# A change to a kernel

A Trainium2 kernel in raw Bass. Each change is traced through the code before it is run; then its result is given, and at the end why.

## The inputs

From the reference program:

~~~python
D_MODEL = 1024
BATCH = 1
SEQ = 256
DEPTH = 2
CTX_LEN = 256
GRID_W = 64
HEAD_DIM = 64
N_GROUPS = 4
GROUP_W = D_MODEL // N_GROUPS
MIX_W = N_GROUPS * GROUP_W
HEADS_PER_GROUP = GROUP_W // HEAD_DIM
CHUNK = 128
DIFF_D = HEAD_DIM // 2
NA_ROWS = 8
NA_COLS = 16
NA_QCOLS = 16
NA_KCOLS = 32
N_EXPERTS = 16
EXPERT_FF = D_MODEL
CAPACITY_FACTOR = 2
ROPE_BASE = 10000.0
EPS = 1e-6
DIFF_Q_BLOCK = 128
A_END = 2 * GROUP_W
B_END = A_END + GROUP_W
C_END = B_END + 3 * GROUP_W
IN_W = C_END + 3 * GROUP_W
N_MIXERS = 2
N_LRU_LAYERS = (DEPTH + 1) // 2
N_POOL_LAYERS = DEPTH // 2
D_FF = 11 * D_MODEL // 4
D_RNN = 5 * D_MODEL // 4
LRU_HEADS = 16
LRU_HEAD_DIM = D_RNN // LRU_HEADS
CONV_WIDTH = 4
LRU_C = 8.0
POOL_WINDOWS = (2, 4, 8, 16)
POOL_GROUPS = len(POOL_WINDOWS)
POOL_GROUP_DIM = D_MODEL // POOL_GROUPS
PLE_DIM = 256
RMS_EPS = 1e-6
_drawn_inputs = setup_inputs
def setup_inputs(seed=0):
    out = dict(first_inputs(seed))
    for name, value in second_inputs(seed + 1).items():
        if name != "x":
            out[name + "_2"] = value
    return out
def setup_inputs(seed=0):
    import zlib
    import numpy as np
    out = dict(_drawn_inputs(seed))
    spreads = {}
    factors = {'norm1_g': 5.895,
     'norm2_g': 5.801,
     'head_out_g': 4.436,
     'sgu_b': 199.858,
     'diff_qn_g': 8.0,
     'diff_kn_g': 8.0,
     'diff_lambda': 3.467,
     'na_qn_g': 8.0,
     'na_kn_g': 8.0,
     'na_rpb': 8.0,
     'lru_conv_b_2': 167.872,
     'lru_b_a_2': 200.0,
     'lru_b_x_2': 200.0,
     'pool_b_2': 56.217,
     'ple_norm_2': 194.432,
     'ffn1_norm_2': 8.0,
     'mix_norm_2': 5.462,
     'lru_w_a_2': 41.592,
     'lru_w_x_2': 23.392,
     'lru_a_param_2': 37.936,
     'pool_scale_2': 6.268,
     'ffn2_norm_2': 8.0,
     'lru_w_in_2': 8.0,
     'lru_conv_w_2': 8.0,
     'lru_w_out_2': 8.0,
     'ple_w_gate_2': 2.841}
    for name, (base, spread) in spreads.items():
        noise = np.random.default_rng([zlib.crc32(name.encode()), seed]).standard_normal(out[name].shape)
        drawn = base * np.exp(spread * noise) if base else spread * noise
        out[name] = jnp.asarray(drawn.astype(out[name].dtype))
    for name, factor in factors.items():
        out[name] = (out[name] * factor).astype(out[name].dtype)
    return out
~~~

## The kernel

This version passes the check below. Parts that the changes do not touch are left out, as marked.

~~~python
from contextlib import ExitStack
import math
import numpy as np
import concourse.bass as bass
from concourse import mybir
F32 = mybir.dt.float32
F32R = mybir.dt.float32r
BF16 = mybir.dt.bfloat16
ALU = mybir.AluOpType
ACT = mybir.ActivationFunctionType
AX = mybir.AxisListType.X
P = 128
D = 1024
KT = D // P
N = 256
LAYERS = 2
POOL_NORM, LAST_NORM = 2 * LAYERS + 4 + 1, 2 * LAYERS + 4 * LAYERS
EPS = 1e-6
HEADS, HEAD = 4, 64
# ... lines 20 to 23 left out
EXPERTS = 16
CAP = 2 * N // EXPERTS
D_FF = 11 * D // 4
FT = D_FF // P
PAIRED = FT // 2
# ... lines 29 to 32 left out
PLE_TILES = ((6, 7), (0, 2), (2, 4), (4, 6), (7, 8))
# ... lines 34 to 39 left out
SLOT = 4096
# ... lines 41 to 47 left out
CONST = {"ident": P, "slot_row": CAP, "slot_col": 1, "band_c": P // DIFF, "band_d": P // HEAD, "cos": 4 * DIFF, "sin": 4 * DIFF}
# ... lines 49 to 52 left out
    at = 0
    for key, width in parts.items():
# ... lines 55 to 58 left out
EARLY_PLE = 5
# ... lines 60 to 70 left out
COUNTS = {
# ... lines 72 to 75 left out
    "fourier_uv": 4, "uv_ready": 4, "fourier_done": 4, "fourier_read": 2,
    "c_bands": 16, "d_bands": 16, "c_scores": 32, "c_max": 32, "c_exp": 32, "c_weights": 16, "c_turned": 16, "c_wt": 16, "c_pv": 16, "c_out": 4,
# ... lines 78 to 86 stand in the diff
SETUP = {"memsets": 1, "expand": 2, "lru_abs": 3, "lru_rate": 4}
def before(name, layer):
    return COUNTS[name] * layer
LAST_GROUP = 3 * KT
def proj_jobs(layer):
    tiles = range(4)
    own = range(4) if layer == 0 else range(2)
# ... lines 94 to 102 left out
def build(nc, dram, out_t):
    ctx = ExitStack()
    with ctx:
        def sb(name, shape, dt=F32):
            return ctx.enter_context(nc.sbuf_tensor(name, shape, dt))
        sems = {}
        def sem(name):
            if name not in sems:
                sems[name] = ctx.enter_context(nc.semaphore(name))
            return sems[name]
# ... lines 113 to 117 left out
        ring_r, ring_top_r, h_buf_r, arena_r = large(ctx, "_r", F32R)
# ... lines 119 to 126 left out
        mod = sb("mod", [P, LAYERS, 48, 2])
        gain1 = sb("gain1", [P, KT, 2])
        gain2 = sb("gain2", [P, KT, 2])
# ... lines 130 to 137 left out
        ps = ctx.enter_context(nc.psum_tensor("ps", [P, 8, 512], F32))
        def part(lo, hi):
            return arena[:, lo:hi]
# ... lines 141 to 171 left out
        h_flat = h_buf[:, :, :].rearrange("p k t -> p (k t)")
# ... lines 173 to 180 left out
        aff_t, work, slot_id, cum = (h_flat[:, a:a + N] for a in range(2048, 3072, N))
        logit_parts = h_flat[:, 3072:3584]
        h_flat_r = h_buf_r[:, :, :].rearrange("p k t -> p (k t)")
# ... lines 184 to 205 stand in the diff
        rstd2 = part(0, 256)
# ... lines 207 to 222 left out
        ident = const[:, columns(CONST, "ident")]
        slot_row = const[:, columns(CONST, "slot_row")]
# ... lines 225 to 236 left out
        tok_rstd, exp_table, one_col = small[:, 468:472], small[:, 472:473], small[:, 480:481]
# ... lines 238 to 250 stand in the diff
        norms += [(N, 1)] * (4 * LAYERS + 1)
# ... lines 252 to 309 left out
        home_of = {chunk_at[name, l] + c: (name, l, c) for name, l, c in HOMES}
# ... lines 311 to 313 left out
        last_user, at = {}, 0
# ... lines 315 to 333 left out
        def halves(n):
# ... lines 335 to 341 stand in the diff
            eng.wait_ge(slot_loaded[slot_of[n]][j], 16 * sum(loads[m] for m in same))
        def piece(n, j):
            return slice(halved[n] * j // steps_of[n], halved[n] * (j + 1) // steps_of[n])
        def halve_lead(act, n, j=None):
            for i in range(steps_of[n]) if j is None else (j,):
# ... lines 347 to 349 left out
                act.activation(halves(n)[0][:, at], slot(n)[:, at], ACT.Copy).then_inc(sem("chunk_lead"), 1)
        def halve_rest(dve, n, j=None):
            for i in range(steps_of[n]) if j is None else (j,):
# ... lines 353 to 355 left out
                dve.tensor_tensor(rest, slot(n)[:, at], lead, ALU.subtract).then_inc(sem("chunk_halved"), 1)
# ... lines 357 to 362 left out
        def _(sp):
# ... lines 364 to 374 left out
            read_to = {}
            loaded_tables = []
            def tables(n):
# ... lines 378 to 385 left out
                sp.dma_start(rel_bias, dram["rel_bias"][l]).then_inc(sem("rel_bias_loaded"), 16)
            def head_tables(l):
                if l > 0:
                    sp.wait_ge(sem("qk_ready"), 2 + before("qk_ready", l - 1))
                    sp.wait_ge(sem("sgu_done"), 1 + before("sgu_done", l - 1))
                    sp.wait_ge(sem("moe_added"), LAST_GROUP + KT + before("moe_added", l - 1))
                sp.dma_start(rows[:, :], dram["rows"][l]).then_inc(sem("rows_loaded"), 16)
                sp.dma_start(sgu_t, dram["sgu_t"][l]).then_inc(sem("rows_loaded"), 16)
            def load(n, name, width, lo=0, first=True, pieces=None):
                at = read_to.get(name, 0)
                if first and slot_free[n]:
                    sp.wait_ge(weights_used, slot_free[n])
                tables(n)
                width //= parts_of[n]
                pieces = range(parts_of[n]) if pieces is None else pieces
                read_to[name] = at + P * width * len(pieces)
                lo += width * pieces[0]
                for j in pieces:
                    src = dram[name][at:at + P * width].rearrange("(p n) -> p n", p=P)
# ... lines 405 to 422 stand in the diff
                    if chunk_at["ada", step] + j in home_of:
                        read_to["ada_w"] += P * SLOT
                    else:
# ... lines 426 to 431 stand in the diff
                for c in range(PAIRED):
                    load(n + c, "ffn_w", SLOT)
                for d in range(KT):
                    load(n + PAIRED + d, "ffn_w", FT * P)
            for l in range(LAYERS):
# ... lines 437 to 459 left out
                if l == 0:
                    for step in range(5, 6):
                        ada(step)
                for e in range(EXPERTS):
# ... lines 464 to 476 stand in the diff
                        load(chunk_at["ple_proj", 0], "ple_w", 2 * D + 2 * N)
# ... lines 478 to 497 left out
            for lo in (0, KT // 2):
                hi = lo + KT // 2
# ... lines 500 to 589 left out
        def norm_in_lead(act, i, shift, streams=range(2), tiles=range(KT)):
            for s in streams:
                for k in tiles:
                    act.wait_ge(sem("norm_scaled"), scaled_before[i] + KT * s + k + 1)
                    act.activation(in_lead[:, k, N * s:N * s + N], in_exact[:, k, N * s:N * s + N], ACT.Identity,
                                   bias=shift[:, k, s:s + 1]).then_inc(sem("norm_in_led"), 1)
# ... lines 596 to 656 left out
        def tokens_of(l, j):
            s, which, a = j // 4, j // 2 % 2, j % 2
            return (which + s) % 2, 2 * s + a, (4, 5, 6, 1, 2, 3, 1, 2)[j]
        def turned_first(l):
            return 6 if l == 0 else 4
# ... lines 662 to 673 left out
            return (2, 3) if c % 2 else (4, 5)
        def up_banks(c):
            return (0, 1) if c % 2 else (6, 7)
        Y_BANKS, MIX_BANKS = (1, 2, 0, 4, 3, 7, 1, 2), (5, 6, 1, 2, 3, 4, 5, 6)
        def column_groups(l):
            width = 512 if l == 0 else 256
            return width, width // P
        def expert_pieces(l, j, half):
            rows_, width = slice(CAP * j, CAP * j + CAP), column_groups(l)[0]
            if l == 0:
                return [(o[rows_, 512 * half:512 * half + 512], ps[CAP * (2 * half + s):CAP * (2 * half + s) + CAP, 3, :])
# ... lines 685 to 690 left out
        def _(pe):
# ... lines 692 to 702 left out
            def stay_busy(bank, times):
                one = zeros[:, :]
                four = bass.AP(one.tensor, one.offset, [list(one.ap[0]), [0, 4], list(one.ap[1])])
                for _ in range(times):
                    pe.matmul(ps[:, bank, :], one, four, start=True, stop=True, skip_group_check=True)
# ... lines 708 to 719 left out
            def ada_products(step, pieces=range(KT // 2)):
                n = chunk_at["ada", step]
                if 0 in pieces:
                    pe.wait_ge(sem("cond_ready"), 2)
                    pe.wait_ge(sem("ada_mod"), step + 1)
                for k in (2 * i + half for i in pieces for half in range(2)):
                    if k % 2 == 0:
                        chunk(n + k // 2)
                    for j in range(4):
                        at = 2048 * (k % 2) + 512 * j
                        c = n + k // 2
                        w = HOMES[home_of[c]][k % 2][:, 512 * j:512 * j + 512] if c in home_of else slot(c)[:, at:at + 512]
                        mm = pe.matmul(ps[32 * j:32 * j + 32, 7, :], cond[:, k, :], w, start=k == 0, stop=k == KT - 1)
                        if k == 0 and j == 0:
                            release(mm)
                    if k % 2:
                        mm.then_inc(weights_used, 1)
# ... lines 737 to 753 left out
            def ada_turn(step):
                pe.wait_ge(sem("ada_rows"), step + 2)
                for b in range(4):
                    mm = pe.transpose(ps[:, 7, P * b:P * b + P], ada_rows(step)[:, P * b:P * b + P], ident)
                mm.then_inc(sem("ada_turned"), 1)
# ... lines 759 to 837 left out
                    pe.wait_ge(sem("ada_mod"), 3)
# ... lines 839 to 1018 left out
                pe.wait_ge(sem("ada_mod"), 3 if l == 0 else 6)
# ... lines 1020 to 1052 left out
            def turn_tokens(l, j):
                half, t, bank = tokens_of(l, j)
                for k in range(4):
                    mm = pe.transpose(ps[:, bank, P * k:P * k + P], x_res[:, 4 * half + k, P * t:P * t + P], ident)
                mm.then_inc(sem("h_turned"), 1)
# ... lines 1058 to 1066 left out
            def route(l):
                tiles = 4 if l == 0 else 2
                streams = tiles // 2
# ... lines 1070 to 1078 left out
                for t in range(tiles):
                    mm = pe.transpose(ps[0:EXPERTS, 0, P * t:P * t + P], logit[:, EXPERTS * t:EXPERTS * t + EXPERTS], ident)
                mm.then_inc(sem("route_turned"), 1)
# ... lines 1082 to 1090 stand in the diff
                                      ident[0:rows_, 0:rows_])
# ... lines 1092 to 1144 stand in the diff
                    mm = pe.matmul(ps[:, 4 + g, :], expand[:, P * g:P * g + P],
                                   spread_rows[0:64, s, :, :].rearrange("p w t -> p (w t)"), start=True, stop=True)
                mm.then_inc(sem("spread"), 1)
# ... lines 1148 to 1153 stand in the diff
                    for s in range(streams):
                        mm = pe.matmul(ps[:, moe_bank(l, g, d), N * s:N * s + N], (o_lat, o_ctx)[s][:, P * d:P * d + P],
                                       scatter(l)[:, s, g, :], start=True, stop=True)
                    mm.then_inc(sem("moe_out"), 1)
            def expert_product(out, stationary, c, at, width, start, stop):
# ... lines 1159 to 1162 left out
                homes = HOMES[home_of[c]]
# ... lines 1164 to 1169 left out
            def experts(l):
                m = 2 * CAP if l == 0 else CAP
                streams = m // CAP
                width, blocks = column_groups(l)
                hid_t = hid_exp_t[:, 0:P * blocks].rearrange("p (b q m) -> p b q m", b=blocks, m=m)
# ... lines 1175 to 1184 stand in the diff
                            if k % 4 * parts_of[c] % 4 == 0:
                                loaded(pe, c, k % 4 // 2)
                            if k == 0 and which == 0 and e:
                                pe.wait_ge(sem("exp_silu"), e + before("exp_silu", l))
                            if k == 0 and which == 1 and e:
                                pe.wait_ge(sem("exp_hid"), e + before("exp_hid", l))
# ... lines 1191 to 1195 left out
                        if e == 0 and l == 0:
                            spread_group(l, which)
                        elif e == 0 and which:
# ... lines 1199 to 1206 stand in the diff
                    mm.then_inc(sem("exp_turned"), 1)
# ... lines 1208 to 1210 left out
                    for k in range(KT):
# ... lines 1212 to 1214 left out
                        for q in range(D // width):
                            mm = expert_product(ps[q * m:q * m + m, 3, 0:width], hid_t[:, k % blocks, k // blocks, :], c,
# ... lines 1217 to 1222 stand in the diff
            def early_ple():
                w = slot(chunk_at["ple_proj", 0])
                p = w[:, 2 * D:2 * D + 2 * N].rearrange("p (k t) -> p k t", k=2)
                loaded(pe, chunk_at["ple_proj", 0])
                pe.wait_ge(sem("moe_added"), KT + before("moe_added", 1))
# ... lines 1228 to 1235 left out
            def ffn(i, norm):
                n = chunk_at["ffn", i]
                if i == 0:
                    pe.wait_ge(sem("moe_added"), LAST_GROUP + 4 + before("moe_added", 1))
# ... lines 1240 to 1242 left out
                    pe.wait_ge(sem("ple_proj_copied"), 4)
                else:
                    pe.wait_ge(sem("norm_std"), POOL_NORM + 1)
                for c in range(PAIRED):
                    w, banks = halves(n + c), gate_banks(c) + up_banks(c)
# ... lines 1248 to 1436 left out
                    pe.wait_ge(sem("ple_proj_copied"), 4 * l + 2)
# ... lines 1438 to 1496 left out
            pe.wait_ge(sem("ple_proj_copied"), 4 * LAYERS)
# ... lines 1498 to 1505 left out
        def _(act):
            count = [0]
            def link(ins):
                count[0] += 1
                ins.then_inc(sem("act_chain"), 1)
                act.wait_ge(sem("act_chain"), count[0])
            def ada_group(step):
                act.wait_ge(weights_used, chunk_at["ada", step] + 4)
                act.activation(ada_rows(step), ps[:, 7, :], ACT.Copy).then_inc(sem("ada_rows"), 1)
# ... lines 1515 to 1567 left out
            def attention_c(l):
                todo = units(l)
                def softmax(u):
# ... lines 1571 to 1577 left out
                    for m in range(2):
                        i = 2 * u + m
                        act.wait_ge(sem("c_max"), i + 1 + before("c_max", l))
                        act.activation(expo[:, weights_at(u) + m, 0:width], ps[:, 2 * (u % 3) + m, 0:width], ACT.Exp,
                                       bias=c_max[:, i:i + 1], accum_out=c_den[:, i:i + 1]).then_inc(sem("c_exp"), 1)
# ... lines 1583 to 1653 left out
            def y_std(l, piece):
# ... lines 1655 to 1658 left out
                act.activation(ss, ss, ACT.Sqrt, bias=eps_col[:, 0:1], scale=1.0 / HEAD).then_inc(sem("y_std"), 1)
            def lead_of_y(l, tiles_):
                for k in tiles_:
                    act.wait_ge(sem("y_turned"), k + 1 + before("y_turned", l))
                    width = 2 * N if l == 0 else N
                    act.activation(out_lead[:, k, 0:width], ps[:, Y_BANKS[k], 0:width], ACT.Copy,
                                   scale=head_gain(l)[:, k:k + 1]).then_inc(sem("y_t"), 1)
            def route(l):
# ... lines 1667 to 1672 left out
                act.activation(logit[:, 0:EXPERTS * tiles], logit[:, 0:EXPERTS * tiles], ACT.Exp).then_inc(sem("logits_exp"), 1)
                act.wait_ge(sem("tok_rstd"), 1 + before("tok_rstd", l))
# ... lines 1675 to 1695 stand in the diff
                act.wait_ge(sem("spread_rows"), streams + before("spread_rows", l))
                for e in range(EXPERTS):
                    g, j = divmod(e, 4)
                    first = expert_chunk(l, e)
                    act.wait_ge(weights_used, first + 2)
                    act.activation(hid_exp[:, 0:width], ps[:, 0, 0:width], ACT.Silu).then_inc(sem("exp_silu"), 1)
                    if l and e == EARLY_PLE + 1:
                        ple_copies(0)
                    if e == 0:
# ... lines 1705 to 1712 stand in the diff
                    act.wait_ge(sem("scatter_ready"), streams + before("scatter_ready", l))
                    for out, own in expert_pieces(l, j, 0):
                        ins = act.activation(out, own, ACT.Copy)
                    ins.then_inc(sem("o_read"), 1)
            def ffn_evict(i, c):
                done = PAIRED * i + c
                gates, hidden = silu_f[:, c % 2, :, :], hid_f[:, c % 2, :, :]
                bank, up = gate_banks(c)[0], up_banks(c)[0]
                act.wait_ge(sem("ffn_products"), 2 * done + 1)
                act.activation(gates, ps[:, bank:bank + 2, N:2 * N], ACT.Copy).then_inc(sem("ffn_products_rest"), 1)
                act.wait_ge(sem("ffn_products"), 2 * done + 2)
                if done >= 2:
                    act.wait_ge(sem("ffn_halved"), done - 1)
                act.activation(hidden, ps[:, up:up + 2, N:2 * N], ACT.Copy).then_inc(sem("ffn_products_rest"), 1)
# ... lines 1727 to 1729 left out
                act.activation(hid[:, 2 * c:2 * c + 2, 0:N], hidden, ACT.Copy).then_inc(sem("ffn_led"), 1)
# ... lines 1731 to 1815 left out
            def pooling():
# ... lines 1817 to 1819 left out
                act.wait_ge(sem("tok_rstd"), 1 + before("tok_rstd", LAYERS))
                for g in (0, 2):
                    act.wait_ge(sem("pool_mapped"), g + 1)
                    for t in range(2):
                        ins = act.activation(pool_z[:, t, N * g:N * g + N], ps[:, 4 + g, N * t:N * t + N], ACT.Copy,
                                             scale=tok_rstd[:, t:t + 1])
# ... lines 1826 to 1836 left out
                        .then_inc(sem("ple_proj_copied"), 1)
            def ple(l, norm, gain, following):
# ... lines 1839 to 1844 left out
                def sigmoid(j):
                    lo, hi = PLE_TILES[j]
# ... lines 1847 to 1882 left out
            for l in range(LAYERS):
# ... lines 1884 to 1886 left out
                n, shift = chunk_at["w_in", l], mod[:, l, 0:KT, :]
# ... lines 1888 to 1950 left out
                act.wait_ge(sem("moe_added"), start + d + 1)
# ... lines 1952 to 1968 left out
        def _(dve):
            count = [0]
            def link(ins):
                count[0] += 1
                ins.then_inc(sem("dve_chain"), 1)
                dve.wait_ge(sem("dve_chain"), count[0])
            def bc(ap, n):
                return bass.AP(ap.tensor, ap.offset, [list(x) for x in ap.ap] + [[0, n]])
            def bc_mid(ap, n):
                a = [list(x) for x in ap.ap]
                return bass.AP(ap.tensor, ap.offset, a[:-1] + [[0, n]] + a[-1:])
            def ada_group(step):
                l, i = divmod(step, 3)
                dve.wait_ge(sem("ada_turned"), step + 2)
                turned = ps[:, 7, :].rearrange("p (b j s) -> p j b s", b=4, j=4)[:, :, :, 0:2]
                bias = vec1[:, l, 16 * i:16 * i + 16].rearrange("p (j b) -> p j b", b=4)
                dst = mod[:, l, 16 * i:16 * i + 16, :].rearrange("p (j b) s -> p j b s", b=4)
                for s in range(2):
                    ins = dve.tensor_tensor(dst[:, :, :, s], turned[:, :, :, s], bias, ALU.add)
                    if s == 0:
                        link(ins)
                ins.then_inc(sem("ada_mod"), 1)
                dve.wait_ge(sem("ada_mod"), step + 2)
# ... lines 1992 to 2003 left out
                ins.then_inc(sem("ada_mod"), 1)
                dve.wait_ge(sem("ada_mod"), half + 1)
# ... lines 2006 to 2214 left out
            def merge(l):
# ... lines 2216 to 2218 left out
                i, streams = 2 * l + 1, tiles // 2
# ... lines 2220 to 2236 left out
            def route(l):
                tiles = 4 if l == 0 else 2
                streams = tiles // 2
                rows_ = 48 if l == 0 else 16
                raw = ps[:, 0, 0:EXPERTS * tiles].rearrange("p (t e) -> p t e", t=tiles)
# ... lines 2242 to 2253 stand in the diff
                dve.reciprocal(tok_rstd[:, 0:tiles], tok_rstd[:, 0:tiles]).then_inc(sem("tok_rstd"), 1)
                dve.wait_ge(sem("tok_rstd"), 1 + before("tok_rstd", l))
# ... lines 2256 to 2259 left out
                dve.tensor_tensor(lg, lg, bc(r_max[:, 0:tiles], EXPERTS), ALU.subtract).then_inc(sem("logits_shifted"), 1)
                if l == 0:
                    link(dve.memset(aff_t[0:48, :], 0.0))
                dve.wait_ge(sem("logits_exp"), 1 + before("logits_exp", l))
# ... lines 2264 to 2271 stand in the diff
                src = aff_t
                for r in range(CAP // 8):
# ... lines 2274 to 2276 left out
                link(dve.tensor_scalar(slot_id[0:rows_, :], work[0:rows_, :], -1.0, None, ALU.is_equal))
# ... lines 2278 to 2311 stand in the diff
                    none = bass.AP(none.tensor, none.offset, [list(none.ap[0]), [0, 2], [0, 2], list(none.ap[1])])
                    link(dve.tensor_copy(rows_of[0:64, :, :].rearrange("p w (a t) -> p w a t", a=2), none))
                    link(dve.tensor_copy(rows_of[0:EXPERTS, 0, :], aff))
# ... lines 2315 to 2330 stand in the diff
                    ins = dve.scalar_tensor_tensor(scatter(l)[:, s, g, :], ps[:, 4 + g, N:2 * N], slot_col, aff_bc[:, g, :],
                                                   ALU.is_equal, ALU.mult)
                ins.then_inc(sem("scatter_ready"), 1)
            def moe_add(l, g, tiles=range(KT)):
                for d in tiles:
# ... lines 2336 to 2340 left out
                    ins.then_inc(sem("moe_added"), 1)
            def experts(l):
                streams = 2 if l == 0 else 1
                width, _ = column_groups(l)
                for e in range(EXPERTS):
# ... lines 2346 to 2349 left out
                    dve.wait_ge(sem("exp_silu"), e + 1 + before("exp_silu", l))
                    dve.wait_ge(weights_used, first + 4)
                    hid = hid_exp[:, 0:width]
                    dve.tensor_tensor(hid, hid, ps[:, 1, 0:width], ALU.mult).then_inc(sem("exp_hid"), 1)
# ... lines 2354 to 2357 left out
                    if e == 0 and streams == 2:
# ... lines 2359 to 2366 stand in the diff
                        ins = dve.tensor_copy(out, own)
# ... lines 2368 to 2370 left out
            def ffn_evict(i, c):
                done = PAIRED * i + c
                gates, hidden = silu_f[:, c % 2, :, :], hid_f[:, c % 2, :, :]
                bank, up = gate_banks(c)[0], up_banks(c)[0]
                dve.wait_ge(sem("ffn_products_rest"), 2 * done + 1)
                dve.tensor_tensor(gates, ps[:, bank:bank + 2, 0:N], gates, ALU.add)\
                    .then_inc(sem("ffn_products_read"), 1)
                dve.wait_ge(sem("ffn_products_read"), 2 * done + 1)
                dve.tensor_tensor(gates, gates, bc_mid(rstd2, 2), ALU.mult).then_inc(sem("ffn_gate_scaled"), 1)
                dve.wait_ge(sem("ffn_products_rest"), 2 * done + 2)
                dve.tensor_tensor(hidden, ps[:, up:up + 2, 0:N], hidden, ALU.add)\
                    .then_inc(sem("ffn_products_read"), 1)
                dve.wait_ge(sem("ffn_products_read"), 2 * done + 2)
                dve.wait_ge(sem("ffn_silu"), done + 1)
# ... lines 2385 to 2516 left out
            def pooling():
# ... lines 2518 to 2524 left out
                dve.reciprocal(tok_rstd[:, 0:2], tok_rstd[:, 0:2]).then_inc(sem("tok_rstd"), 1)
                dve.wait_ge(sem("tok_rstd"), 1 + before("tok_rstd", LAYERS))
# ... lines 2527 to 2534 left out
                scale, following = vec2[:, columns(VEC2, "pool_scale")], norm_gain("ffn2_norm", 1)
# ... lines 2536 to 2563 left out
                    dve.wait_ge(sem("ple_proj_copied"), 4 * l + 4)
# ... lines 2565 to 2703 left out
    half = DIFF // 2
# ... lines 2705 to 2713 left out
    scale = 1.0 / math.sqrt(N * HEAD)
# ... lines 2715 to 2739 left out
    both = [np.concatenate([feat(a[n + "_2"][l]) for l in range(LAYERS)], 1)
            for n in ("ffn1_norm", "mix_norm", "ffn2_norm", "ple_norm")]
# ... lines 2742 to 2748 left out
    def by_partition(w, pieces=()):
# ... lines 2750 to 2768 left out
        l, which = divmod(i, 2)
# ... lines 2770 to 2784 left out
        both = [krows(w, 0, 2).reshape(P, -1) for w in (a["ple_w_proj_2"][l], a["p_2"][l, 0].T)]
# ... lines 2786 to 2839 left out
~~~

## The check

Each version is built for the chip and then run in the instruction-level simulator with its race detector on. The run must end, and the outputs must be finite and agree with the reference within bounds. A version can fail by a data race, a semaphore race, a deadlock, NaN or inf, wrong values, a read of memory that it has not written, or a refusal by the build. The simulator fills memory that was never written with NaN and refuses most reads of bytes that still belong to an earlier tile.

## Change 1, to the kernel above

~~~diff
--- before.py
+++ after.py
@@ -78,9 +78,9 @@
     "d_scores": 16, "d_max": 16, "d_exp": 16, "d_turned": 16, "d_wt": 16, "d_pv": 16, "d_out": 16,
     "y_squares": 5, "y_sums": 5, "y_std": 4, "y_normed": 4, "y_turned": 8, "y_t": 8, "y_rest": 8, "mix_out": 8, "mix_added": 8,
     "mix_squares_added": 1, "tok_rstd": 1, "logits": 5, "logits_shifted": 1, "logits_exp": 1,
-    "h_turned": 8, "h_tok_lead": 8, "h_tok_rest": 8,
+    "h_turned": 8, "h_tok": 8,
     "aff": 1, "route_turned": 2, "slots": 1, "spread_rows": 2, "spread": 2, "aff_copied": 2,
-    "gather_ready": 3, "scatter_ready": 2, "gathered": 16, "picked_act": 8, "picked_dve": 8,
+    "scatter_ready": 2, "one_hot": 16, "picked": 32, "picked_copied": 32, "picked_turned": 32, "picked_ready": 32,
     "exp_silu": 16, "exp_hid": 16, "exp_turned": 16, "exp_hid_t": 16, "o_read": 32,
     "moe_out": 32, "moe_added": 32, "router_scaled": 1,
 }
@@ -184,22 +184,24 @@
         spread_rows = h_flat_r[:, 3072:4096].rearrange("p (s w t) -> p s w t", s=2, w=2)
         aff_bc = part(6144, 7168).rearrange("p (g t) -> p g t", g=4)
         expand_in = part(8192, 8704)[0:64, :]
-        def h_tok(l):
-            at = arena_r[:, 10240:14336] if l == 0 else arena_r[:, 8192:10240]
-            return at.rearrange("p (t f) -> p t f", f=D)
-        h_tok_rest = [a.rearrange("p (t f) -> p t f", t=4) for a in (arena_r[:, 4096:6144], h_flat_r[:, 0:2048])]
+        def h_tok(l, t):
+            pair = part(4096, 6144) if l == 0 and t < 2 else h_flat[:, 0:2048]
+            return pair.rearrange("p (a f) -> p a f", a=2)[:, t % 2, :]
         o_lat, o_ctx = part(6144, 7168), part(7168, 8192)
         def scatter(l):
             at = part(8192, 10240) if l == 0 else part(7168, 8192)
             return at.rearrange("p (s g t) -> p s g t", g=4, t=N)
-        def gather(l):
-            at = arena_r[:, 14336:16384] if l == 0 else arena_r[:, 5120:6144]
-            return at.rearrange("p (t e s) -> p t e s", e=EXPERTS, s=CAP)
+        def one_hot(e):
+            at = 1536 + 4 * CAP * (e % 2)
+            return part(at, at + 4 * CAP).rearrange("p (t s) -> p t s", t=4)
+        picked_tok = part(1024, 1536).rearrange("p (s b f) -> p s b f", s=2, b=2)
         HOMES = {
+            ("experts", 0, 2): [part(10240, 14336)],
             ("ada", 5, 0): [part(8192, 10240), part(14336, 16384)],
             ("experts", 1, 3): [part(14336, 16384), part(6144, 8192)],
             ("experts", 1, 8): [part(2048, 4096), x_res[:, :, N:2 * N]],
             ("experts", 1, 9): [part(10240, 14336)],
+            ("experts", 1, 10): [part(8192, 10240), part(4096, 6144)],
         }
         hid_exp, hid_exp_t = h_flat[:, 2048:2560], h_flat[:, 2560:3072]
         h_lead, h_rest = h_buf_r[:, :, 0:N], h_buf_r[:, :, N:2 * N]
@@ -238,13 +240,10 @@
         lru_s = [sb(f"lru_s{i}", [P, RT]) for i in range(6)]
         slot_tokens = sb("slot_tokens", [P, 4, EXPERTS])
         top8 = sb("top8", [P, 8])
-        def picked_of(l):
+        def picked_of(l, e):
             m = 2 * CAP if l == 0 else CAP
-            return part(0, 8 * KT * m).rearrange("p (e k m) -> p e k m", e=8, k=KT)
-        def picked_bank(l, b):
-            s, pair = divmod(b, 4)
-            out = picked_of(l).rearrange("p e k m -> p k e m")[:, 2 * pair:2 * pair + 2, :, CAP * s:CAP * s + CAP]
-            return out, ps[:, 4 + pair, :].rearrange("p (k e s) -> p k e s", k=2, e=8)
+            at = 512 * (e % 2)
+            return part(at, at + KT * m).rearrange("p (k m) -> p k m", k=KT)
         norms = []
         for l in range(LAYERS):
             norms += [(2 * N, 2), (2 * N, 2) if l == 0 else (N, 1)]
@@ -335,7 +334,8 @@
             return in_ring(ring_r, ring_top_r, rest_of[n]), in_ring(ring_r, ring_top_r, slot_of[n])
         def loaded(eng, n, j=0):
             if n in home_of:
-                same = [a for key, a in HOMES.items() if key[0] == "ada" or home_of[n][0] == "experts"]
+                own = home_of[n][0:2] == ("experts", 1)
+                same = [a for key, a in HOMES.items() if own or key[0:2] != ("experts", 1)]
                 eng.wait_ge(sem("homes_loaded"), 16 * sum(len(a) for a in same))
                 return
             same = [m for m in range(n + 1) if slot_of[m] == slot_of[n] and j < parts_of[m]]
@@ -405,18 +405,19 @@
                     sp.dma_start(slot(n)[:, lo:lo + width], src).then_inc(slot_loaded[slot_of[n]][j], 16)
                     at += P * width
                     lo += width
-            def load_home(name, l, c, array, at):
+            def load_home(name, l, c, array, at, pieces=None):
                 src = dram[array][at:at + P * SLOT].rearrange("(p n) -> p n", p=P)
-                width = SLOT // len(HOMES[name, l, c])
-                for j, home in enumerate(HOMES[name, l, c]):
+                homes = HOMES[name, l, c]
+                width = SLOT // len(homes)
+                for j in range(len(homes)) if pieces is None else pieces:
                     cols_ = src[:, width * j:width * j + width]
-                    if len(home.shape) == 3:
+                    if len(homes[j].shape) == 3:
                         cols_ = cols_.rearrange("p (k t) -> p k t", k=KT)
-                    sp.dma_start(home, cols_).then_inc(sem("homes_loaded"), 16)
-            def load_expert_home(c):
+                    sp.dma_start(homes[j], cols_).then_inc(sem("homes_loaded"), 16)
+            def load_expert_home(l, c, pieces=None):
                 e, which = divmod(c, 6)
-                load_home("experts", 1, c, ("exp_gate", "exp_up", "exp_down")[which // 2],
-                          P * SLOT * (2 * (EXPERTS + e) + which % 2))
+                load_home("experts", l, c, ("exp_gate", "exp_up", "exp_down")[which // 2],
+                          P * SLOT * (2 * (EXPERTS * l + e) + which % 2), pieces)
             def ada(step):
                 first = read_to.get("ada_w", 0)
                 for j in range(4):
@@ -426,6 +427,7 @@
                         load(chunk_at["ada", step] + j, "ada_w", SLOT)
                 if step == 5:
                     sp.wait_ge(sem("d_pv"), len(units(0)))
+                    load_expert_home(0, 2)
                     load_home("ada", 5, 0, "ada_w", first)
             def ffn(i):
                 n = chunk_at["ffn", i]
@@ -464,13 +466,16 @@
                     for c in range(6):
                         if l and e == 0 and c == 4:
                             sp.wait_ge(sem("fourier_done"), 2 + before("fourier_done", 1))
-                            load_expert_home(8)
+                            load_expert_home(1, 8)
                             sp.wait_ge(sem("d_pv"), len(units(1)) + before("d_pv", 1))
-                            load_expert_home(3)
-                            load_expert_home(9)
+                            load_expert_home(1, 3)
+                            load_expert_home(1, 9)
+                            load_expert_home(1, 10, (0,))
                         name = ("exp_gate", "exp_up", "exp_down")[c // 2]
+                        if l and (e, c) == (1, 4):
+                            load_expert_home(1, 10, (1,))
                         if expert_chunk(l, e) + c in home_of:
-                            read_to[name] += P * SLOT
+                            read_to[name] = read_to.get(name, 0) + P * SLOT
                         else:
                             load(expert_chunk(l, e) + c, name, SLOT)
                     if l and e == EARLY_PLE:
@@ -1082,9 +1087,13 @@
                 for j in range(first, turned_first(l)):
                     turn_tokens(l, j)
                 if l == 0:
-                    ada_products(5, range(3))
-                if l:
-                    stay_busy(3, 31)
+                    ada_products(5, (0,))
+                    for j in range(turned_first(l), 8):
+                        pe.wait_ge(sem("h_tok"), j - 2)
+                        turn_tokens(l, j)
+                    ada_products(5, (1, 2))
+                else:
+                    stay_busy(3, 26)
                 pe.wait_ge(sem("slots"), 1 + before("slots", l))
                 for a in range(2):
                     mm = pe.transpose(ps[:, 0, 48 * a:48 * a + rows_], slot_id[0:rows_, P * a:P * a + P],
@@ -1092,53 +1101,37 @@
                 mm.then_inc(sem("route_turned"), 1)
                 if l == 0:
                     ada_products(5, (3,))
-                if l:
+                else:
                     stay_busy(3, 2)
-                gather_half(l, 0)
-            def gather_half(l, half):
+                pe.wait_ge(sem("h_tok"), 2 * tiles + before("h_tok", l))
+                pick_products(l, 0)
+                if l == 0:
+                    ada_turn(5)
+                pick_turns(l, 0)
+            def pick_products(l, e):
                 streams = 2 if l == 0 else 1
-                banks = 4 * streams
-                if half:
-                    pe.wait_ge(sem("gather_ready"), streams + 1 + before("gather_ready", l))
-                    pe.wait_ge(sem("moe_added"), KT + before("moe_added", l))
-                    if l:
-                        pe.wait_ge(sem("ple_proj_copied"), 4)
-                for b in range(banks):
-                    s, pair = divmod(b, 4)
-                    if half == 0 and b == 4:
-                        for j in (6, 7):
-                            pe.wait_ge(sem("h_tok_rest"), j - 2 + before("h_tok_rest", l))
-                            turn_tokens(l, j)
-                    if half == 0 and pair == 0:
-                        if s:
-                            pe.wait_ge(sem("h_tok_rest"), 6 + before("h_tok_rest", l))
-                            stay_busy(3, 6)
-                        pe.wait_ge(sem("gather_ready"), s + 1 + before("gather_ready", l))
-                        pe.wait_ge(sem("h_tok_rest"), (2, 8)[s] + before("h_tok_rest", l))
-                    if half == s == 0 and pair == 2:
-                        pe.wait_ge(sem("h_tok_rest"), 4 + before("h_tok_rest", l))
-                        if l == 0:
-                            ada_turn(5)
-                    if l == half == s == 0 and pair == 3:
-                        pe.wait_ge(sem("ada_mod"), 7)
-                    if s:
-                        done = (banks * half + b - 4) // 2 + 1
-                        name = ("picked_act", "picked_dve")[b % 2]
-                        pe.wait_ge(sem(name), done + before(name, l))
-                    for i in range(2):
-                        k = 2 * pair + i
-                        at = P * (k % 4)
-                        for a in range(2):
-                            t = 2 * s + a
-                            one_hot = gather(l)[:, t, 8 * half:8 * half + 8, :].rearrange("p e s -> p (e s)")
-                            pe.matmul(ps[:, 4 + pair, N * i:N * i + N], h_tok(l)[:, t, P * k:P * k + P], one_hot,
-                                      start=a == 0, stop=False)
-                            mm = pe.matmul(ps[:, 4 + pair, N * i:N * i + N], h_tok_rest[k // 4][:, t, at:at + P], one_hot,
-                                           start=False, stop=a == 1)
-                    mm.then_inc(sem("gathered"), 1)
+                pe.wait_ge(sem("one_hot"), e + 1 + before("one_hot", l))
+                if e:
+                    pe.wait_ge(sem("exp_silu"), e + before("exp_silu", l))
+                for s in range(streams):
+                    for a in range(2):
+                        for q in range(4):
+                            mm = pe.matmul(ps[CAP * q:CAP * q + CAP, 0, N * s:N * s + N], one_hot(e)[:, 2 * s + a, :],
+                                           h_tok(l, 2 * s + a)[:, N * q:N * q + N], start=a == 0, stop=a == 1)
+                    mm.then_inc(sem("picked"), 1)
+            def pick_turns(l, e):
+                streams = 2 if l == 0 else 1
+                for s in range(streams):
+                    pe.wait_ge(sem("picked_copied"), streams * e + s + 1 + before("picked_copied", l))
+                    for b in range(2):
+                        at = N * s + P * b
+                        mm = pe.transpose(ps[:, 2, at:at + P], picked_tok[:, s, b, :], ident)
+                    mm.then_inc(sem("picked_turned"), 1)
             def spread_group(l, s):
                 pe.wait_ge(sem("setup_made"), SETUP["expand"])
                 pe.wait_ge(sem("spread_rows"), s + 1 + before("spread_rows", l))
+                if l == s == 0:
+                    pe.wait_ge(sem("ada_mod"), 7)
                 if s:
                     pe.wait_ge(sem("scatter_ready"), s + before("scatter_ready", l))
                 for g in range(4):
@@ -1148,6 +1141,8 @@
             def scatter_group(l, g):
                 streams = 2 if l == 0 else 1
                 pe.wait_ge(sem("o_read"), 2 * (4 * g + 4) + before("o_read", l))
+                if l and g == (EARLY_PLE + 3) // 4 - 1:
+                    pe.wait_ge(sem("ple_proj_copied"), 4)
                 for d in range(KT):
                     if KT * g + d >= 4 and moe_bank(l, g, d) >= 4:
                         pe.wait_ge(sem("moe_added"), KT * g + d - 3 + before("moe_added", l))
@@ -1175,10 +1170,8 @@
                 for e in range(EXPERTS):
                     g, j = divmod(e, 4)
                     n = expert_chunk(l, e)
-                    if e % 8 == 0:
-                        pe.wait_ge(sem("picked_act"), 2 * streams * (e // 8 + 1) + before("picked_act", l))
-                        pe.wait_ge(sem("picked_dve"), 2 * streams * (e // 8 + 1) + before("picked_dve", l))
-                    xe = picked_of(l)[:, e % 8, :, :]
+                    pe.wait_ge(sem("picked_ready"), streams * (e + 1) + before("picked_ready", l))
+                    xe = picked_of(l, e)
                     for which in range(2):
                         for k in range(KT):
                             c = n + 2 * which + k // 4
@@ -1199,8 +1192,8 @@
                             spread_group(l, 0)
                     if j == 0 and g:
                         scatter_group(l, g - 1)
-                    if e == 7:
-                        gather_half(l, 1)
+                    if e + 1 < EXPERTS:
+                        pick_products(l, e + 1)
                     pe.wait_ge(sem("exp_hid"), e + 1 + before("exp_hid", l))
                     for b in range(blocks):
                         mm = pe.transpose(ps[:, 2, P * b:P * b + P], hid_exp[:, P * b:P * b + P], ident)
@@ -1217,6 +1210,8 @@
                                                 D * (k % 4) + width * q, width, k == 0, k == KT - 1)
                         if k % 4 == 3:
                             mm.then_inc(weights_used, 1)
+                        if k == 3 and e + 1 < EXPERTS:
+                            pick_turns(l, e + 1)
                     if l and e == EARLY_PLE:
                         early_ple()
                 scatter_group(l, 3)
@@ -1675,21 +1670,17 @@
                 for j in range(2 * tiles):
                     half, t, bank = tokens_of(l, j)
                     act.wait_ge(sem("h_turned"), j + 1 + before("h_turned", l))
-                    act.activation(h_tok(l)[:, t, 512 * half:512 * half + 512], ps[:, bank, :], ACT.Copy, scale=tok_rstd[:, t:t + 1])\
-                        .then_inc(sem("h_tok_lead"), 1)
-                    if j == 5:
-                        ada_group(5)
-                pick(l, 0)
-            def pick(l, half):
-                banks = 8 if l == 0 else 4
-                for b in range(0, banks, 2):
-                    act.wait_ge(sem("gathered"), banks * half + b + 1 + before("gathered", l))
-                    out, own = picked_bank(l, b)
-                    for k in range(2):
-                        i, s = 2 * (b % 4) + k, slice(b // 4, b // 4 + 1)
-                        ins = act.activation(out[:, k, :, :], own[:, k, :, :], ACT.Identity, bias=mod[:, l, 3 * KT + i, s],
-                                             scale=gain2[:, i, s])
-                    ins.then_inc(sem("picked_act"), 1)
+                    act.activation(h_tok(l, t)[:, 512 * half:512 * half + 512], ps[:, bank, :], ACT.Copy, scale=tok_rstd[:, t:t + 1])\
+                        .then_inc(sem("h_tok"), 1)
+                if l == 0:
+                    ada_group(5)
+                pick_copies(l, 0)
+            def pick_copies(l, e):
+                streams = 2 if l == 0 else 1
+                for s in range(streams):
+                    act.wait_ge(sem("picked"), streams * e + s + 1 + before("picked", l))
+                    act.activation(picked_tok[:, s, :, :], ps[:, 0, N * s:N * s + N].rearrange("p (b f) -> p b f", b=2), ACT.Copy)\
+                        .then_inc(sem("picked_copied"), 1)
             def experts(l):
                 streams = 2 if l == 0 else 1
                 width, blocks = column_groups(l)
@@ -1705,8 +1696,8 @@
                         for s in range(streams):
                             act.wait_ge(sem("spread"), s + 1 + before("spread", l))
                             act.activation(aff_bc, ps[:, 4:8, 0:N], ACT.Copy).then_inc(sem("aff_copied"), 1)
-                    if e == 7:
-                        pick(l, 1)
+                    if e + 1 < EXPERTS:
+                        pick_copies(l, e + 1)
                     act.wait_ge(sem("exp_turned"), e + 1 + before("exp_turned", l))
                     act.activation(hid_exp_t[:, 0:P * blocks], ps[:, 2, 0:P * blocks], ACT.Copy).then_inc(sem("exp_hid_t"), 1)
                     act.wait_ge(weights_used, first + 6)
@@ -2242,12 +2233,6 @@
                 of_shift = ps[:, 7, 0:EXPERTS * streams].rearrange("p (s e) -> p s e", s=streams)
                 lg = logit[:, 0:EXPERTS * tiles].rearrange("p (t e) -> p t e", t=tiles)
                 by_stream = logit[:, 0:EXPERTS * tiles].rearrange("p (s a e) -> p s a e", s=streams, a=2)
-                def token_rest(j):
-                    half, t, bank = tokens_of(l, j)
-                    dve.wait_ge(sem("h_tok_lead"), j + 1 + before("h_tok_lead", l))
-                    dve.scalar_tensor_tensor(h_tok_rest[half][:, t, :], ps[:, bank, :], tok_rstd[:, t:t + 1],
-                                             h_tok(l)[:, t, 512 * half:512 * half + 512], ALU.mult, ALU.subtract)\
-                        .then_inc(sem("h_tok_rest"), 1)
                 dve.wait_ge(sem("logits"), 3 + before("logits", l))
                 dve.tensor_copy(logit_parts[:, 0:P * tiles], ps[:, 0, 0:P * tiles]).then_inc(sem("logits"), 1)
                 dve.wait_ge(sem("norm_std"), 2 * l + 2)
@@ -2264,8 +2249,6 @@
                 link(dve.tensor_reduce(r_sum[:, 0:tiles], lg, AX, ALU.add))
                 link(dve.reciprocal(r_sum[:, 0:tiles], r_sum[:, 0:tiles]))
                 dve.tensor_tensor(lg, lg, bc(r_sum[:, 0:tiles], EXPERTS), ALU.mult).then_inc(sem("aff"), 1)
-                token_rest(0)
-                token_rest(1)
                 dve.wait_ge(sem("route_turned"), 1 + before("route_turned", l))
                 for s in range(streams):
                     link(dve.tensor_copy(aff_t[32 * s:32 * s + EXPERTS, :], ps[0:EXPERTS, 0, N * s:N * s + N]))
@@ -2278,34 +2261,17 @@
                 ones = bass.AP(one_col[0:rows_, :].tensor, one_col[0:rows_, :].offset, [list(one_col[0:rows_, :].ap[0]), [0, N]])
                 link(dve.tensor_tensor_scan(cum[0:rows_, :], ones, slot_id[0:rows_, :], 0.0, ALU.mult, ALU.add))
                 dve.tensor_tensor(slot_id[0:rows_, :], cum[0:rows_, :], slot_id[0:rows_, :], ALU.mult).then_inc(sem("slots"), 1)
-                def one_hots(lo, hi, s):
-                    for t in (2 * s, 2 * s + 1):
-                        ins = dve.tensor_tensor(gather(l)[:, t, lo:hi, :], bc(slot_tokens[:, t, lo:hi], CAP), bc_mid(slot_row, hi - lo),
-                                                ALU.is_equal)
-                    return ins
-                token_rest(2)
                 dve.wait_ge(sem("route_turned"), 2 + before("route_turned", l))
                 turned = ps[:, 0, 0:96].rearrange("p (a r) -> p a r", a=2)
-                dve.wait_ge(sem("h_turned"), turned_first(l) + before("h_turned", l))
+                dve.wait_ge(sem("h_turned"), 2 * tiles + before("h_turned", l))
                 for s in range(streams):
                     ins = dve.tensor_copy(slot_tokens[:, 2 * s:2 * s + 2, :], turned[:, :, 32 * s:32 * s + EXPERTS])
                 link(ins)
-                one_hots(0, 8, 0).then_inc(sem("gather_ready"), 1)
-                token_rest(3)
+                pick_one_hot(l, 0)
                 if l == 0:
-                    token_rest(4)
-                    token_rest(5)
                     ada_group(5)
-                    one_hots(0, 8, 1).then_inc(sem("gather_ready"), 1)
-                    pick(l, 0, (1, 3))
-                    token_rest(6)
-                    token_rest(7)
-                    pick(l, 0, (5, 7))
-                else:
-                    pick(l, 0, (1, 3))
-                for s in range(streams):
-                    ins = one_hots(8, EXPERTS, s)
-                ins.then_inc(sem("gather_ready"), 1)
+                pick_scaled(l, 0)
+                pick_one_hot(l, 1)
                 for s in range(streams):
                     aff, rows_of = aff_t[32 * s:32 * s + EXPERTS, :], spread_rows[:, s, :, :]
                     none = zeros[0:64, :]
@@ -2315,16 +2281,20 @@
                     link(dve.tensor_copy(rows_of[0:EXPERTS, 1, :], slot_id[32 * s:32 * s + EXPERTS, :]))
                     dve.tensor_tensor(rows_of[32:32 + EXPERTS, 0, :], aff, rows_of[0:EXPERTS, 0, :], ALU.subtract)\
                         .then_inc(sem("spread_rows"), 1)
-            def pick(l, half, todo):
-                banks = 8 if l == 0 else 4
-                for b in todo:
-                    dve.wait_ge(sem("gathered"), banks * half + b + 1 + before("gathered", l))
-                    out, own = picked_bank(l, b)
-                    for k in range(2):
-                        i, s = 2 * (b % 4) + k, slice(b // 4, b // 4 + 1)
-                        ins = dve.tensor_scalar(out[:, k, :, :], own[:, k, :, :], gain2[:, i, s], mod[:, l, 3 * KT + i, s],
-                                                ALU.mult, ALU.add)
-                    ins.then_inc(sem("picked_dve"), 1)
+            def pick_one_hot(l, e):
+                tiles = 4 if l == 0 else 2
+                dve.tensor_tensor(one_hot(e)[:, 0:tiles, :], bc(slot_tokens[:, 0:tiles, e], CAP), bc_mid(slot_row, tiles),
+                                  ALU.is_equal).then_inc(sem("one_hot"), 1)
+            def pick_scaled(l, e):
+                streams = 2 if l == 0 else 1
+                for s in range(streams):
+                    dve.wait_ge(sem("picked_turned"), streams * e + s + 1 + before("picked_turned", l))
+                    own = ps[:, 2, N * s:N * s + N].rearrange("p (b q m) -> p b q m", b=2, q=4)
+                    out = picked_of(l, e)[:, :, CAP * s:CAP * s + CAP].rearrange("p (q b) m -> p b q m", b=2)
+                    scale = gain2[:, :, s].rearrange("p (q b) -> p b q", b=2)
+                    shift = mod[:, l, 3 * KT:4 * KT, s].rearrange("p (q b) -> p b q", b=2)
+                    link(dve.tensor_tensor(out, own, bc(scale, CAP), ALU.mult))
+                    dve.tensor_tensor(out, out, bc(shift, CAP), ALU.add).then_inc(sem("picked_ready"), 1)
             def spread_out(l, s):
                 dve.wait_ge(sem("aff_copied"), s + 1 + before("aff_copied", l))
                 for g in range(4):
@@ -2359,8 +2329,10 @@
                         spread_out(l, 1)
                     if l == 0 and e == 2:
                         softplus_rate()
-                    if e == 7:
-                        pick(l, 1, range(1, 4 * streams, 2))
+                    if e + 1 < EXPERTS:
+                        pick_scaled(l, e + 1)
+                    if e + 2 < EXPERTS:
+                        pick_one_hot(l, e + 2)
                     dve.wait_ge(weights_used, first + 6)
                     dve.wait_ge(sem("scatter_ready"), streams + before("scatter_ready", l))
                     for out, own in expert_pieces(l, j, 1):
~~~

### Trace

1. Hunks in order.
   - COUNTS: `h_tok` replaces lead/rest. `gather_ready`, `gathered` and `picked_act/dve` go. `one_hot` 16 and `picked`, `picked_copied`, `picked_turned`, `picked_ready` at 32 arrive.
   - Buffers: `h_tok(l, t)` in arena 4096:6144 or `h_flat[0:2048]`; `one_hot(e)` at 1536 + 128·(e%2); `picked_tok` 1024:1536; `picked_of(l, e)` at 512·(e%2).
   - HOMES: new homes (0,2) and (1,10), the latter loaded in two pieces.
   - `loaded`: new home sums. SP: load order of the homes.
   - PE route: all token turns before `slots`; `pick_products` into bank 0, `pick_turns` into bank 2; `ada_mod` 7 wait moved to `spread_group`; `ple_proj_copied` wait moved to `scatter_group`.
   - PE experts: waits `picked_ready`; products for e+1 after the up product; turns at k == 3 of the down product.
   - ACT: one token copy per j, `ada_group(5)` after the loop, `pick_copies`.
   - DVE: `token_rest` gone; `pick_one_hot`, `pick_scaled`.

2. Home counts. For (0,2) and ada 5, `same` holds 1 + 2 entries, so the wait is 48. SP issues (0,2), then ada's two: 48. For layer 1 it is 1+2+2+2+1+2 = 10 entries, so 160. The last DMA is issued at (e, c) == (1, 4). PE needs 160 at expert 0, chunk 3. Can SP reach it? Ring loads c4, c5, c6 and c7 stand before it, while PE has released c0 to c2. In ring order c7 is the seventh, so four ring slots suffice. The ring size is left out, but each ada step takes four chunks. Nothing printed makes a deadlock.

3. Sizes. Layer 0 `picked_of`: 8·64 = 512, so 0:512 and 512:1024. `picked_tok`: 2·2·128 = 512, ending at 1536. `one_hot`: 4·32 = 128 each, ending at 1792. These are disjoint, and below home (1,8) at 2048.

4. Index check of the pick. Products put feature 256q + 128b + f on partitions 32q..32q+31. Turning `picked_tok[:, s, b, :]` gives columns (q, m) within b. `own` reads `(b q m)`, and `out` takes k = 2q + b through `(q b)`; `scale` and `shift` use the same split. Values match. The operands have three free dims each, which the "three 3-D patterns" named by the Trainium skill's page on DVE scalar operands can hold if partitions are apart, as the SBUF page describes.

5. Token turns, layer 0. j=6 reuses bank 1 of j=3 and waits `h_tok` 4. j=7 reuses bank 2 of j=4 and waits 5. Both are covered. Layer 1 turns four tokens in banks 4, 5, 6, 1. Before products PE waits `h_tok` 2·tiles: 8 or 4. Earlier users of `h_flat[0:2048]` lie in lines left out.

6. Route progress in layer 0. ACT: eight copies, then `ada_group(5)`, then `pick_copies(0)`. PE: ada pieces, `slots`, piece 3, products, `ada_turn(5)`, turns. DVE: `h_turned` 8, `one_hot` 1, `ada_group(5)`, `pick_scaled`. Each wait meets an increment already ahead of it, so no cycle.

7. Reuse between experts. `one_hot(e+2)` overwrites `one_hot(e)` after DVE has waited `picked_turned` for e+1, which follows the PE products of e. `picked_of(e+1)` overwrites the buffer of e-1, also after those turns. `picked_tok` for e+1 is written after `picked` of e+1, behind the turns of e. The skill states that matmuls complete in program order. Bank 0 products for e+1 wait `exp_silu` e+1. At e=15 the guards stop all three engines.

8. Accumulation in bank 0. For each quadrant q: a=0 starts, a=1 stops, and then s=1 starts. The second start clears bits, not data, and the s=0 group is complete. No value is lost.

9. Is bank 0 free of a PE write while ACT reads? `pick_products`: `mm.then_inc(sem("picked"), 1)` stands inside `for s in range(streams)`. In layer 0, e=0:
   - s=0: eight matmuls write columns 0:256 of bank 0, partitions 0–127; `picked` becomes 1.
   - PE goes on without a wait: s=1 writes columns 256:512 of the same bank, all four quadrants.
   - ACT waits `picked` 1 and copies `ps[:, 0, 0:256]`, all partitions.
   
   No line between the two s trips makes PE wait for `picked_copied`; the first such wait is in `pick_turns`, after both trips. The columns differ, but the skill's PSUM page says different columns of one bank × quadrant still collide, for a TensorE write against a ScalarE read, and that guarding must go by bank × quadrant.

10. The same in bank 2. `pick_turns` s=0 writes columns 0:256 and raises `picked_turned` to 1. DVE `pick_scaled` s=0 then reads them. PE's s=1 turns wait only for `picked_copied` 2, an ACT event, and write columns 256:512 of bank 2. Nothing orders DVE's read against that write. In layer 1 streams is 1, so both conflicts exist only in layer 0, for all 16 experts.

11. Is there a closing line elsewhere? The removed code raised `gathered` once per bank, after both i halves. `scatter_group` raises `moe_out` after both s halves. `spread_group(l, 1)` waits `scatter_ready` before writing the shared banks again. `expert_pieces(0, ...)` puts ACT on quadrants 0 and 1 and DVE on quadrants 2 and 3. The new loops have no such guard.

12. Remaining places. `spread_group` waits `ada_mod` 7 before the scatter can overwrite the ada home at 8192:10240. The `exp_hid_t` wait before `pick_turns` at k == 3 is probably in left-out lines, since `hid_t` is read there.

13. Weighing. Values, counts and progress hold on the printed lines. The unordered same-bank accesses are on every layer 0 pick, first in bank 0 between PE's s=1 products and ACT's s=0 copy, with PE free to run on at once. A bank conflict report is the expected first failure. The remaining doubt is whether disjoint columns are flagged.

Verdict before the run: it fails with a data race (chance of passing: 24 in 100).

### Result

The version failed with a data race.

~~~text
PsumBankConflict: PSUM bank conflict (core 0): Activation READ(ps) and the earlier PE WRITE(ps) both use PSUM bank 0, partitions 0-31, and nothing orders them: the earlier instruction is PE instruction #1352 and engine Activation is only synchronized with PE instructions through #1347.
Prior Instruction I-2618 :  PE Matmult out=[dt.float32@ps_set+256:[[4096, 32], [1, 256]]] in=[dt.float32@h_buf_set+1024:[[4096, 128], [1, 256]], dt.float32@arena_set+1632:[[16384, 128], [1, 32]]] start_tensor_calc=False stop_tensor_calc=True tile_size=(128, 32) tile_position=(0, 0) 
Current Instruction I-13705 : ACT Activation wait:S[picked]>=1 out=[dt.float32@arena_set+1024:[[16384, 128], [1, 256]]] in=[dt.float32@ps_set:[[4096, 128], [1, 256]], 0, 1, 0] func=ActivationFunctionType.Copy  update:S[picked_copied]++1
~~~

## Trying a fix

Step 9 found it: the PE Matmult at `ps_set+256` is the s=1 product, and Activation reads bank 0 after `S[picked]>=1`, hence synchronized only through PE #1347, before #1352. Step 10 names the twin in bank 2. Each reader must await both streams' writes.

~~~diff
--- before.py
+++ after.py
@@ -1679,5 +1679,5 @@
                 streams = 2 if l == 0 else 1
                 for s in range(streams):
-                    act.wait_ge(sem("picked"), streams * e + s + 1 + before("picked", l))
+                    act.wait_ge(sem("picked"), streams * (e + 1) + before("picked", l))
                     act.activation(picked_tok[:, s, :, :], ps[:, 0, N * s:N * s + N].rearrange("p (b f) -> p b f", b=2), ACT.Copy)\
                         .then_inc(sem("picked_copied"), 1)
@@ -2289,5 +2289,5 @@
                 streams = 2 if l == 0 else 1
                 for s in range(streams):
-                    dve.wait_ge(sem("picked_turned"), streams * e + s + 1 + before("picked_turned", l))
+                    dve.wait_ge(sem("picked_turned"), streams * (e + 1) + before("picked_turned", l))
                     own = ps[:, 2, N * s:N * s + N].rearrange("p (b q m) -> p b q m", b=2, q=4)
                     out = picked_of(l, e)[:, :, CAP * s:CAP * s + CAP].rearrange("p (q b) m -> p b q m", b=2)
~~~

ACT now reads bank 0 after both product groups, and DVE reads bank 2 after both turn groups. PE reaches both counts without needing `picked_ready`, so no cycle appears; later writes to these banks follow `picked_copied` and `picked_ready`. Counts and space stay as they were, and layer 1 waits are unchanged. The remaining risk is a fault hidden later, most likely around the new homes in layer 1 or the buffers used by left-out lines. Chance of passing: 77 in 100.

The patched version passed the check.

The simulator reports no conflict in bank 0 or bank 2 any more; on a chip the version was not run. The patch cures the fault: the missing order in one bank between each s=0 read and the s=1 writes, which it supplies, was the fault itself. "Each reader must await both streams' writes" is too strong: in `pick_products` a PE wait for `picked_copied` before s=1 would order bank 0 too, though it was not tried. "Without needing `picked_ready`" holds only for the same expert's count: PE does wait for the `picked_ready` of earlier experts. The output of the gate product stands in left-out lines; ACT's `Silu` of `ps[:, 0, 0:width]` places it in bank 0, after the printed `picked_ready` wait. Neither edit was tested alone.

## Why change 1 failed

Accesses by two engines to one PSUM bank × 32-partition quadrant have to be ordered even where their columns differ, as the Trainium skill's PSUM page states. Before the change, `gathered` rose once per bank, after both `i` halves, and PE waited `picked_act` or `picked_dve` before s=1 reused that bank.

By the same page, accesses that overlap in time on a chip raise `PSUM_COLLISION`, and the reader mostly gets wrong data.

The trace in hindsight. Step 9 decided it. The result settles step 13's doubt: the checker does flag disjoint columns of one bank. Step 10's bank 2 conflict between PE and DVE follows from the printed lines, but no message shows it; the patched version orders it as well.

Step 2's ring size, step 5's earlier users of `h_flat[0:2048]` and step 12's "probably in left-out lines" rested on unprinted lines. The patched version's pass speaks for them in the simulator only.

To carry over. When a change signals per stream inside a loop while both streams share one PSUM bank, check that the next trip's TensorE writes are ordered against the other engine's read of the first half, by bank × quadrant and not by column. The same holds for any two engines on one bank × quadrant, reads and writes alike.
